# A change to a kernel

A Trainium2 kernel in raw Bass. Each change is traced through the code before it is run; then its result is given, and at the end why.

## The inputs

From the reference program:

~~~python
D_MODEL = 1024
BATCH = 1
SEQ = 512
DEPTH = 1
MEM_LEN = 256
HEAD_DIM = 64
CONV_CH = D_MODEL // 4
ATTN_HEADS = (3 * D_MODEL // 4) // HEAD_DIM
ATTN_WIDTH = ATTN_HEADS * HEAD_DIM
MIX_WIDTH = CONV_CH + ATTN_WIDTH
IN_WIDTH = 2 * CONV_CH + 3 * ATTN_WIDTH
CONV_KERNEL = 31
DILATED_BRANCHES = ((128, 1), (512, 4), (2048, 16))
ROPE_THETA = 10000.0
MEM_HEADS = 4
MEM_HEAD_DIM = D_MODEL // MEM_HEADS
N_GROUPS = 4
EXPERTS_PER_GROUP = 8
N_EXPERTS = N_GROUPS * EXPERTS_PER_GROUP
TOP_K = 2
EXPERT_FF = D_MODEL // 2
DISPATCH_BLOCK = 256
NORM_EPS = 1e-6
LN_EPS = 1e-5
N_HEADS_ATTN = 8
D_ATTN = N_HEADS_ATTN * HEAD_DIM
Q_BLOCK = 128
D_SSM = D_MODEL // 2
SSM_GROUP = 16
N_SSM_GROUPS = D_SSM // SSM_GROUP
SSM_STATE = 64
DT_MIN = 1e-3
DT_MAX = 1e-1
N_EXPERT_GROUPS = 4
N_EXPERTS_2 = N_EXPERT_GROUPS * EXPERTS_PER_GROUP
D_EXPERT = D_MODEL // 4
D_IN_PROJ = 3 * D_ATTN + N_HEADS_ATTN + D_SSM + 2 * D_MODEL
EPS = 1e-6
NEG_INF = -1e30
_drawn_inputs = setup_inputs
def setup_inputs(seed=0):
    out = dict(first_inputs(seed))
    for name, value in second_inputs(seed + 1).items():
        if name != "x":
            out[name + "_2"] = value
    return out
def setup_inputs(seed=0):
    import zlib
    import numpy as np
    out = dict(_drawn_inputs(seed))
    spreads = {}
    factors = {'xattn_norm_g': 4.065,
     'mem_norm_g': 3.891,
     'b_router': 5.224,
     'norm_mix_g_2': 3.472,
     'q_norm_g_2': 8.0,
     'k_norm_g_2': 6.496,
     'ssm_A_re_2': 64.0,
     'ssm_B_re_2': 3.155,
     'ssm_B_im_2': 3.254,
     'b_router_group_2': 28.421,
     'b_router_expert_2': 17.942,
     'b_group': 3.398,
     'norm_ffn_g_2': 5.241}
    for name, (base, spread) in spreads.items():
        noise = np.random.default_rng([zlib.crc32(name.encode()), seed]).standard_normal(out[name].shape)
        drawn = base * np.exp(spread * noise) if base else spread * noise
        out[name] = __import__('jax').numpy.asarray(drawn.astype(out[name].dtype))
    for name, factor in factors.items():
        out[name] = (out[name] * factor).astype(out[name].dtype)
    return out
~~~

## The kernel

This version passes the check below. Parts that the changes do not touch are left out, as marked.

~~~python
import math
from contextlib import ExitStack
import numpy as np
import concourse.bass as bass
from concourse import mybir
P = 128
F32 = mybir.dt.float32
I32 = mybir.dt.int32
ACT = mybir.ActivationFunctionType
ALU = mybir.AluOpType
AX = mybir.AxisListType.X
D = 1024
SEQ = 512
T = SEQ // P
KD = D // P
MEM = 256
MT = MEM // P
# ... lines 18 to 70 left out
def shared_semaphores():
    shared = {}
    total = {}
    for tag, tiles in (("n1", 4), ("n4", 2), ("nm", 4), ("n5", 0), ("n6", 0), ("n7", 0), ("n9", 0)):
# ... lines 75 to 77 left out
        if tag == "n4":
            names = (("sumsq", MT), ("var", 1), ("rstd", 1), ("xn", MT), ("turned", 4))
        if tag == "nm":
# ... lines 81 to 83 left out
        for what, n in names:
            shared[f"{tag}_{what}"] = (f"norm_{what}", total.get(what, 0))
            total[what] = total.get(what, 0) + n
    counts = {}
    for tag, n in (("n1", 0), ("a1", HEADS * T), ("n5", 0), ("x5", MEM_HEADS * T), ("n6", 0), ("n7", 0), ("f2", 8 * T), ("n9", 0)):
        if not n:
            for what, family, m in (("added", "masked", T if tag == "n7" else 2 * T), ("xa", "probs", T),
                                    ("hd", "pT", T), ("ha", "out", 1 if tag == "n7" else T)):
                if tag == "n1" and what in ("added", "xa"):
                    continue
                shared[f"{tag}_{what}"] = (f"attn_{family}", counts.get(family, 0))
                counts[family] = counts.get(family, 0) + m
            continue
        for what in ("scores", "masked", "probs", "turned", "pT", "rden", "pv", "out"):
            if tag == "x5" and what in ("masked", "rden"):
                continue
            shared[f"{tag}_{what}"] = (f"attn_{what}", counts.get(what, 0))
            if what in ("pv", "out"):
                counts[what] = counts.get(what, 0) + {"a1": HEADS // 2, "x5": KD, "f2": H2 // 2}[tag]
            else:
                counts[what] = counts.get(what, 0) + n
    shared["x5_norm"] = ("a1_norm", HEADS * T * 2 // 3)
    shared["x5_max"] = ("a1_sq", HEADS // 2)
    for t in range(T):
        shared[f"xback_{t}"] = (f"x_tile_{t}", 16)
    for family, tags in (("sum", (("g1", 24), ("m4", 12), ("r3", 8), ("q5", 8), ("r5", 8), ("u", 4), ("glu", 4),
                                  ("fox", 12), ("mx", 32), ("r8", 8))),
                         ("out", (("g1", 24), ("m4", 12), ("fox", 12)))):
        base = 0
        for tag, n in tags:
            shared[f"{tag}_{family}"] = (f"dense_{family}", base)
            base += n
    for what, n in (("gexp", 2), ("gshift", 1), ("hmid", 16 * T), ("logits", T), ("onehot", T), ("ranks", T + 1),
                    ("slots", 3), ("table", 2), ("xinit", 16 * T), ("egate", 1), ("gtab", 1), ("gslot", 1)):
        shared[f"{what}9"] = (f"{what}6", n)
    shared["wr9_in"] = ("wr6_in", 16)
    for g in range(NG):
        shared[f"yadd9_{g}"] = (f"yadd6_{g}", 16 * EG)
    for what, family, first, n in (("lt", "sp_exp", 3, T), ("lsum", "k_done", 4, T), ("rowtok", "sp_ang", 1, 1),
                                   ("planned", "sp_tab", 1, 1)):
        shared[f"{what}6"] = (family, first)
        shared[f"{what}9"] = (family, first + n)
    for what, n in (("up", NE), ("silu", NE), ("hready", NE), ("hturned", NE), ("hTready", NE), ("ysum", NE),
                    ("yready", NE), ("xturned", NE // 2), ("xready", NE // 2)):
        shared[f"{what}9"] = (f"{what}6", n)
    for q in range(4):
        shared[f"xg9_{q}"] = (f"xg6_{q}", 16 * NE // 2 // 4)
    for i in range(6):
        shared[f"w9_{i}"] = (f"w6_{i}", (16 if i % 2 else 32) * len(range(i // 2, NE, 3)))
    for slot in range(RING):
        shared[f"w_landed1_{slot}"] = (f"w_landed0_{slot}", 16 * 16 // RING)
    shared["w_used1"] = ("w_used0", 16)
    return shared
# ... lines 137 to 150 left out
def build(nc, a, out):
    es = ExitStack()
    with es:
# ... lines 154 to 156 left out
        def S(name):
            name = RECYCLED.get(name, name)
            name = SHARED.get(name, (name, 0))[0]
            if name not in sems:
                sems[name] = es.enter_context(nc.semaphore(name))
            return sems[name]
        def since(name):
            return SHARED.get(name, (name, 0))[1]
        ps = es.enter_context(nc.psum_tensor("ps", [P, 8, 512], F32))
# ... lines 166 to 198 left out
        def end_stage(name, eng):
            stage_n[name] += 1
            eng.drain().then_inc(S("stage_done"), 1)
            eng.wait_ge(S("stage_done"), 3 * stage_n[name])
        def after_stage(eng, n):
            eng.wait_ge(S("stage_done"), 3 * n)
        def link(name, eng, ins):
            chain_n[name] += 1
            ins.then_inc(S(f"{name}_chain"), 1)
            eng.wait_ge(S(f"{name}_chain"), since(f"{name}_chain") + chain_n[name])
        def accumulate(out_, pairs):
            for i, (l, r) in enumerate(pairs):
                last = nc.tensor.matmul(out_, l, r, start=i == 0, stop=i == len(pairs) - 1)
            return last
        def keep_busy(bank, n):
            for _ in range(n):
                nc.tensor.matmul(ps[:, bank, :].rearrange("p (a n) -> p a n", a=4), ident[:, :],
                                 ident[:, :].unsqueeze(1).to_broadcast([P, 4, P]), start=True, stop=True)
        chunks = []
        def dense(name, w, c0, c1):
            chunks.append((name, w, c0, c1))
# ... lines 220 to 228 stand in the diff
        for nm in ("g0", "g1", "t0", "h0", "t1", "h1"):
            chunks.append((nm, None, 0, 0))
        dense("glu", a["w_glu_2"][0], 0, 512)
        for nm, c0 in (("q", 0), ("k", 512), ("v", 1024)):
            dense(nm, w2i, c0, c0 + 512)
        for c in range(2):
            dense(f"ga{c}", w2i, 2056 + 512 * c, 2568 + 512 * c)
            dense(f"gs{c}", w2i, 3080 + 512 * c, 3592 + 512 * c)
            dense(f"pa{c}", a["w_proj_attn_2"][0], 512 * c, 512 * c + 512)
            dense(f"ps{c}", a["w_proj_ssm_2"][0], 512 * c, 512 * c + 512)
        for c in range(2):
            dense(f"w_out_2{c}", a["w_out_2"][0], 512 * c, 512 * c + 512)
        place = {}
        landed = {}
        for i, (nm, w, c0, c1) in enumerate(chunks):
            part = i >= n_first
            j = i - n_first if part else i
            slot = (j + 2 * part) % RING
            landed[part, slot] = landed.get((part, slot), 0) + (64 if nm in ("t0", "t1") else 16)
            place[nm] = (part, j, slot, w.shape[0] // P if w is not None else 0, c1 - c0, landed[part, slot])
        def weight(nm):
            _, _, slot, kt, w, _ = place[nm]
            return ring[:, slot, 0:kt * w].rearrange("p (k n) -> p k n", k=kt)
        def arrived(pe, nm):
            part, _, slot, _, _, count = place[nm]
            pe.wait_ge(S(f"w_landed{int(part)}_{slot}"), since(f"w_landed{int(part)}_{slot}") + count)
        def place_of(nm):
            return ring[:, place[nm][2], :]
        def load_part(sp, part):
            for i, (nm, w, c0, c1) in enumerate(chunks):
                if (i >= n_first) != part:
                    continue
                _, j, slot, _, _, _ = place[nm]
# ... lines 262 to 269 left out
                hf = int(nm[1]) if w is None else 0
                if w is not None:
                    sp.dma_start(weight(nm), w[:, c0:c1].rearrange("(k p) n -> p k n", p=P)).then_inc(done, 16)
                elif nm[0] == "g":
                    sp.dma_start(place_of(nm), Gm[:, 4096 * hf:4096 * hf + 4096]).then_inc(done, 16)
                elif nm[0] == "h":
                    sp.dma_start(place_of(nm).rearrange("p (a n) -> p a n", n=256),
                                 Hm[:, 8 * hf:8 * hf + 8, :].rearrange("p i (c n) -> p (i c) n", c=2)[:, :, 32:288]
                                 ).then_inc(done, 16)
                else:
                    for s2 in range(4):
                        sp.dma_start(place_of(nm)[32 * s2:32 * s2 + 32, :].rearrange("r (a n) -> r a n", a=2),
                                     Tm[s2, 64 * hf:64 * hf + 64].rearrange("(a r) i q n -> r a (i q n)", a=2)
                                     ).then_inc(done, 16)
                if nm == "u":
# ... lines 285 to 362 left out
        def stage1_pe(pe):
# ... lines 364 to 372 left out
            for g in range(16 + 2):
                if g < 16:
                    f = FT[g]
                    if g == 0:
                        arrived(pe, "in0")
                    elif f % 4 == 0:
                        arrived(pe, f"in{f // 4}")
                    if g >= 6:
                        pe.wait_ge(S("g1_out"), since("g1_out") + g - 5)
                    wv = weight(f"in{f // 4}")
                    last = accumulate(ps[:, g % 6, :], [(wv[:, k, (f % 4) * P:(f % 4) * P + P], hT[:, k, :])
                                                        for k in range(KD)])
                    last.then_inc(S("g1_sum"), 1)
                    if g in (3, 7, 11, 15):
                        pe.wait_ge(S("g1_sum"), since("g1_sum") + g + 1)
                        pe.sem_inc(S("w_used0"), 1)
# ... lines 389 to 397 left out
            for c, w in ((4, 512), (5, 256)):
                arrived(pe, f"in{c}")
                for t in range(T):
                    g = 16 + (c - 4) * T + t
                    pe.wait_ge(S("g1_out"), since("g1_out") + g - 5)
                    last = accumulate(ps[:, g % 6, 0:w], [(hT[:, k, t * P:t * P + P], weight(f"in{c}")[:, k, :])
# ... lines 404 to 408 left out
                pe.sem_inc(S("w_used0"), 1)
            end_stage("pe", pe)
# ... lines 411 to 418 left out
        def stage1_act(act):
# ... lines 420 to 445 left out
            for g in range(24):
# ... lines 447 to 452 left out
                elif g < 16:
# ... lines 454 to 459 left out
                    nc.scalar.copy(raw(f), ps[:, g % 6, :]).then_inc(S("raw_ready"), 1)
                    act.wait_ge(S("raw_ready"), f + 1)
                    act.sem_inc(S("g1_out"), 1)
                else:
                    t, c = (g - 16) % T, (g - 16) // T
                    w = 512 if c == 0 else 256
                    nc.scalar.copy(v1[:, t, c * 512:c * 512 + w], ps[:, g % 6, 0:w]).then_inc(S("g1_out"), 1)
                    if g == 17:
                        act.wait_ge(S("conv_turned"), 1)
                        for i in range(2):
                            nc.scalar.copy(ctok[:, 2 * i:2 * i + 2, :],
# ... lines 471 to 475 left out
            end_stage("act", act)
        def stage1_dve(dve):
# ... lines 478 to 480 left out
            dve.sem_inc(S("halves_set"), 1)
# ... lines 482 to 484 left out
            dve.sem_inc(S("zeros"), 1)
# ... lines 486 to 509 left out
            for c in range(2):
# ... lines 511 to 513 left out
                dve.sem_inc(S("g1_out"), 1)
# ... lines 515 to 554 left out
            rb = lambda nm: row(nm).unsqueeze(1).to_broadcast([P, T, CONV])
# ... lines 556 to 573 left out
            end_stage("dve", dve)
# ... lines 575 to 603 left out
        memx = work[:, 9216:11264].rearrange("p (m n) -> p m n", m=MT)
        memT = work[:, 4096:6144].rearrange("p (k n) -> p k n", k=KD)
# ... lines 606 to 612 left out
        def attn1_pe(pe):
# ... lines 614 to 627 left out
            def memory_turned():
                for t in range(MT):
                    pe.wait_ge(S("n4_xn"), since("n4_xn") + t + 1)
                pe.wait_ge(S("a1_masked"), since("a1_masked") + N1)
                for k in range(KD):
                    for t in range(MT):
                        last = nc.tensor.transpose(ps[:, k // 2, (k % 2) * MEM + t * P:(k % 2) * MEM + t * P + P],
# ... lines 635 to 671 left out
            end_stage("pe", pe)
        def attn1_dve(dve):
            def L(i):
                link("dve", dve, i)
            for i in range(N1 + 5):
# ... lines 677 to 697 left out
                if i == 24:
                    dve.wait_ge(S("n4_sumsq"), since("n4_sumsq") + MT)
                    dve.tensor_scalar(st[:, 8:8 + MT], st[:, 0:MT], 1.0 / D, EPS, ALU.mult, ALU.add).then_inc(
# ... lines 701 to 706 left out
            for b in (1, 3):
                dve.wait_ge(S("n4_turned"), since("n4_turned") + b + 1)
                dve.tensor_tensor(memT[:, 2 * b:2 * b + 2, :], ps[:, b, :].rearrange("p (k n) -> p k n", k=2),
                                  col("mem_g", 2 * b, 2).unsqueeze(2).to_broadcast([P, 2, MEM]), ALU.mult)
# ... lines 711 to 714 left out
            end_stage("dve", dve)
# ... lines 716 to 719 left out
        def attn1_act(act):
            for i in range(N1 + 8):
# ... lines 722 to 738 left out
                if i == 12:
                    act.wait_ge(S("n4_sumsq"), since("n4_sumsq") + MT)
# ... lines 741 to 746 left out
                if i == N1 + 6:
                    for b in (0, 2):
                        act.wait_ge(S("n4_turned"), since("n4_turned") + b + 1)
                        for k in (2 * b, 2 * b + 1):
                            nc.scalar.activation(memT[:, k, :], ps[:, b, (k % 2) * MEM:(k % 2) * MEM + MEM], ACT.Identity,
                                                 scale=col("mem_g", k))
            end_stage("act", act)
        def attn1_pool(pool):
            for j in range(N1):
# ... lines 756 to 758 left out
                if j == 26:
                    norm_pool("n4", MT)
            pool.wait_ge(S("nm_var"), since("nm_var") + 1)
            nc.gpsimd.tensor_tensor(rstd1, var1, halves[:, 0:T], ALU.pow).then_inc(S("nm_rstd"), 1)
        def conv_mix_pe(pe):
            for t in range(T):
                pe.wait_ge(S("nm_xn"), since("nm_xn") + t + 1)
            for k in range(2):
                pe.wait_ge(S("m4_out"), since("m4_out") + 5 + k)
                for t in range(T):
                    last = nc.tensor.transpose(ps[:, 4 + k, t * P:t * P + P], ctok[:, t, k * P:k * P + P], ident[:, :])
                last.then_inc(S("nm_turned"), 1)
        def conv_mix_act(act):
            for k in range(2):
                act.wait_ge(S("nm_turned"), since("nm_turned") + k + 1)
                nc.scalar.activation(hT[:, k, :], ps[:, 4 + k, :], ACT.Identity, scale=col("conv_out_g", k))
        kx = work[:, 6144:8192].rearrange("p (k n) -> p k n", k=KD)
        vx = work[:, 8192:10240].rearrange("p (m n) -> p m n", m=MT)
        A5 = Area(kx_end := 5 * 2048)
        pxT = lambda h: (work[:, 0:1024] if h % 2 else big1[:, 0:1024]).rearrange("p (m q) -> p m q", m=MT)
        qx = work[:, 0:4096].rearrange("p (k n) -> p k n", k=KD)
        def mem_pe(pe):
            for c in range(2):
                arrived(pe, f"w_xk{c}")
                for i in range(4):
                    f = 4 * c + i
                    last = accumulate(ps[:, f, 0:MEM], [(weight(f"w_xk{c}")[:, k, i * P:i * P + P], memT[:, k, :])
                                                        for k in range(KD)])
                    last.then_inc(S("m4_sum"), 1)
# ... lines 788 to 815 stand in the diff
            s5_scalars_dve(dve)
            end_stage("dve", dve)
        Gm = nc.dram_tensor("ssm_g", [P, SS * PAIR], F32).ap()
        Hm = nc.dram_tensor("ssm_h", [P, SS, 2 * 288], F32).ap()
        Tm = nc.dram_tensor("ssm_t", [4, P, 4, 2, 256], F32).ap()
        Km = nc.dram_tensor("ssm_tabs", [P, 3 * SS * CH], F32).ap()
        small = work[:, 10240:12288]
        raw_bc = small[:, 0:1024]
        B_bar = raw_bc[:, 0:512].rearrange("p (c i n) -> p c i n", c=2, n=16)
        C_raw = raw_bc[:, 512:1024].rearrange("p (c i n) -> p c i n", c=2, n=16)
        sc = small[:, 1024:1344].rearrange("p (a b) -> p a b", b=SS)
        pw = small[:, 1344:1632].rearrange("p (c e b) -> p c e b", c=2, b=SS)
        nim = small[:, 1632:1776].rearrange("p (e b) -> p e b", b=SS)
        prv = small[:, 1776:2032].rearrange("p (c e b) -> p c e b", c=2, b=SS)
        tab_cs = work[:, 0:2 * SS * CH].rearrange("p (a s n) -> p a s n", a=2, n=CH)
        tab_r = junk2[:, :].rearrange("p (s n) -> p s n", n=CH)
        by_quad = lambda v: v.rearrange("p (f q) n -> p q f n", q=4)
        B_mask = spare[:, 7168:8192].rearrange("p (c i h n) -> p c i h n", c=2, i=SS, h=2)
        H_buf = spare[:, 3072:5376].rearrange("p (a f c e h n) -> p a f c e h n", a=2, f=2, c=2, e=9, h=2)
        H_tmp = spare[:, 5376:6528].rearrange("p (a f e n) -> p a f e n", a=4, f=2, e=9)
        G_tmp = work[:, 4096:5120].rearrange("p (a f e n) -> p a f e n", a=4, f=2, e=8)
        B_tmp = spare[:, 5376:6400].rearrange("p (a i n) -> p a i n", a=4, n=16)
# ... lines 838 to 852 left out
        def s5_scalars_dve(dve):
# ... lines 854 to 859 left out
            dve.sem_inc(S("sp_ra"), 1)
            L(dve.tensor_tensor(v(2), ai, v(0), ALU.mult))
            sin_cos_dve(dve, v(2), v(4), v(5), v(6), True)
            dve.sem_inc(S("sp_ang"), 1)
# ... lines 864 to 887 left out
            dve.sem_inc(S("sp_tab"), 1)
# ... lines 889 to 891 left out
            dve.sem_inc(S("tab_sin"), 1)
# ... lines 893 to 923 left out
            dve.sem_inc(S("sp_done"), 1)
        def s5_matrices_pool(pool):
# ... lines 926 to 952 left out
                for h, r in enumerate(halves):
                    op(nc.gpsimd.tensor_copy(B_mask[r, c, :, h, :], B_bar[r, c]))
            settle()
            for u in range(8):
                Q, f0 = u // 2, 2 * (u % 2)
                sh = [P, 2, 9, 16]
                cr, ci = (by_quad(C_raw[:, c])[:, Q, f0:f0 + 2, :].unsqueeze(2).to_broadcast(sh) for c in range(2))
                are, nai = (w.rearrange("p e (f q) -> p q f e", q=4)[:, Q, f0:f0 + 2, :].unsqueeze(3).to_broadcast(sh)
                            for w in (pw[:, 0], nim))
                settle()
                op(tt(H_tmp[:, 0], cr, are, ALU.mult))
                op(tt(H_tmp[:, 1], ci, nai, ALU.mult))
                op(tt(H_tmp[:, 2], cr, nai, ALU.mult))
                op(tt(H_tmp[:, 3], ci, are, ALU.mult))
                settle()
                if u >= 2:
                    pool.wait_ge(S(f"h_out{u % 2}"), 16 * (u // 2))
                for h, r in enumerate(halves):
                    op(tt(H_buf[r, u % 2, :, 0, :, h, :], H_tmp[r, 0], H_tmp[r, 1], ALU.add))
                    op(tt(H_buf[r, u % 2, :, 1, :, h, :], H_tmp[r, 2], H_tmp[r, 3], ALU.subtract))
                settle()
# ... lines 974 to 987 stand in the diff
                    pool.wait_ge(S("n5_turned"), since("n5_turned") + T)
                    op(nc.gpsimd.memset(xn_flat, 0.0))
                sh = [P, 2, 8, 16]
                br, bi = (by_quad(B_bar[:, c])[:, Q, f0:f0 + 2, :].unsqueeze(2).to_broadcast(sh) for c in range(2))
                are, aim = (prv[:, c].rearrange("p e (f q) -> p q f e", q=4)[:, Q, f0:f0 + 2, :].unsqueeze(3).to_broadcast(sh)
                            for c in range(2))
                settle()
                op(tt(G_tmp[:, 0], br, are, ALU.mult))
                op(tt(G_tmp[:, 1], bi, aim, ALU.mult))
                op(tt(G_tmp[:, 2], br, aim, ALU.mult))
                op(tt(G_tmp[:, 3], bi, are, ALU.mult))
                settle()
                area = (spare[:, 3072:7168] if u < 4 else xn_flat)[:, 1024 * (u % 4):1024 * (u % 4) + 1024].rearrange(
                    "p (f c e h n) -> p f c e h n", f=2, c=2, e=8, h=2)
                for h, r in enumerate(halves):
                    op(tt(area[r, :, 0, :, h, :], G_tmp[r, 0], G_tmp[r, 1], ALU.subtract))
                    op(tt(area[r, :, 1, :, h, :], G_tmp[r, 2], G_tmp[r, 3], ALU.add))
                settle()
                pool.sem_inc(S("g_ready"), 1)
            for q in range(4):
                if q:
# ... lines 1009 to 1026 left out
                    pe.wait_ge(S("ks_ready"), 2 * q)
                for f in range(4):
                    for c in range(2):
                        last = nc.tensor.matmul(ps[32 * f:32 * f + 32, 7, 0:256],
                                                B_mask[:, c, q + 4 * f, :, :].rearrange("p h n -> p (h n)"),
                                                Hq[:, f, c, :], start=c == 0, stop=c == 1)
                last.then_inc(S("k_done"), 1)
        def s5_turned_act(act, n):
            i = pair_of(n)
            act.wait_ge(S("gt_turned"), n + 1)
            nc.scalar.copy(G_of(n), ps[:, 6, :]).then_inc(S("gt_out"), 1)
            act.wait_ge(S("gt_out"), n + 1)
            act.dma_start(Gm[:, PAIR * i:PAIR * i + PAIR], G_of(n)).then_inc(S(f"g_out{n % 2}"), 16)
        def s5_kernel_dve(dve, q):
            dve.wait_ge(S("k_done"), q + 1)
            dve.tensor_copy(KS[:, q, 32:256], ps[:, 7, 32:256]).then_inc(S("ks_ready"), 1)
            dve.scalar_tensor_tensor(KS[:, q, 0:32], col("eye32", 0, 32), col("ssm_d", q), ps[:, 7, 0:32], ALU.mult,
                                     ALU.add).then_inc(S("ks_ready"), 1)
        NX = MEM_HEADS * T
        XSCALE = (D // MEM_HEADS) ** -0.5
        def xattn_pe(pe):
            pe.wait_ge(S("n5_hd"), since("n5_hd") + T)
# ... lines 1049 to 1054 stand in the diff
                    last.then_inc(S("q5_sum"), 1)
                pe.wait_ge(S("q5_sum"), since("q5_sum") + 4 * (c + 1))
                pe.sem_inc(S("w_used0"), 1)
            end_stage("pe", pe)
            for i in range(NX + 2):
                if i < NX:
                    h, t = i // T, i % T
                    if i >= 2:
                        pe.wait_ge(S("x5_probs"), since("x5_probs") + i - 1)
                    accumulate(ps[:, i % 2, 0:MEM], [(qx[:, 2 * h + e, t * P:t * P + P], kx[:, 2 * h + e, :])
                                                     for e in range(2)]).then_inc(S("x5_scores"), 1)
                j = i - 2
                if j >= 0 and j % T == T - 1:
                    h = j // T
                    pe.wait_ge(S("x5_pT"), since("x5_pT") + j + 1)
                    for e in range(2):
                        if h >= 1:
                            pe.wait_ge(S("x5_out"), since("x5_out") + 2 * h - 1 + e)
                        accumulate(ps[:, 4 + e, :], [(vx[:, m, (2 * h + e) * P:(2 * h + e + 1) * P], pxT(h)[:, m, :])
                                                     for m in range(MT)]).then_inc(S("x5_pv"), 1)
                if i < NX:
                    s5_turn_pe(pe, i)
                j = i - 1
                if 0 <= j < NX:
# ... lines 1079 to 1081 left out
                    for m in range(MT):
                        last = nc.tensor.transpose(ps[:, 2 + j % 2, m * P:m * P + P], pr(j)[:, m * P:m * P + P], ident[:, :])
                    last.then_inc(S("x5_turned"), 1)
            end_stage("pe", pe)
        def xattn_act(act):
# ... lines 1087 to 1090 left out
            end_stage("act", act)
            for i in range(NX + 2):
                if 1 <= i <= NX:
                    s5_turned_act(act, i - 1)
                if i < NX:
# ... lines 1096 to 1098 left out
                    nc.scalar.activation(pr(i)[:, 0:MEM], ps[:, i % 2, 0:MEM], ACT.Exp, bias=nmax[:, i:i + 1], scale=-1.0,
                                         accum_out=den[:, i:i + 1]).then_inc(S("x5_probs"), 1)
                if i >= 2 and (i - 2) % T == T - 1:
                    h = (i - 2) // T
                    for e in range(2):
                        act.wait_ge(S("x5_pv"), since("x5_pv") + 2 * h + e + 1)
                        nc.scalar.copy(hT[:, 2 * h + e, :], ps[:, 4 + e, :]).then_inc(S("x5_out"), 1)
            for b in range(2):
                act.wait_ge(S(f"g_out{b}"), 16 * SS // 2)
            end_stage("act", act)
        def xattn_dve(dve):
            end_stage("dve", dve)
            for i in range(NX + 2):
                j = i - 2
                if j >= 0:
# ... lines 1114 to 1117 left out
                    dve.tensor_copy(pxT(h)[:, :, t * P:t * P + P],
                                    ps[:, 2 + j % 2, 0:MEM].rearrange("p (m q) -> p m q", m=MT)).then_inc(S("x5_pT"), 1)
                if i < NX:
                    dve.wait_ge(S("x5_scores"), since("x5_scores") + i + 1)
                    dve.tensor_reduce(nmax[:, i:i + 1], ps[:, i % 2, 0:MEM], AX, ALU.min).then_inc(S("x5_max"), 1)
                    dve.wait_ge(S("x5_probs"), since("x5_probs") + i + 1)
                    link("dve", dve, dve.reciprocal(rden[:, 16 + i:17 + i], den[:, i:i + 1]))
                    dve.tensor_scalar(pr(i)[:, 0:MEM], pr(i)[:, 0:MEM], rden[:, 16 + i:17 + i], None,
# ... lines 1126 to 1128 left out
            end_stage("dve", dve)
# ... lines 1130 to 1157 left out
        def resnorm_pe(r, n, src, names, part, m=None):
# ... lines 1159 to 1181 left out
                if t < 2:
                    pe.wait_ge(S(f"{n}_added"), since(f"{n}_added") + T + 2 + t)
                else:
                    pe.wait_ge(S(f"onehot{m}"), since(f"onehot{m}") + t - 1)
                nc.tensor.matmul(logit_tile(t), LT[:, t % 2, :], col("sum36", 0, NG + NE), start=True,
                                 stop=True).then_inc(S(f"lsum{m}"), 1)
            pe = nc.tensor
            for b, nm in enumerate(names):
                arrived(pe, nm)
                for t in range(T):
                    for k in range(KD):
                        last = nc.tensor.matmul(ps[:, b * T + t, :], src(k)[:, t * P:t * P + P], weight(nm)[:, k, :],
                                                start=k == 0, stop=k == KD - 1)
                        if m and b and t >= 2 and k == 1:
                            logits(t - 2)
                        if m and b and t >= 2 and k == 3:
                            lsum(t - 2)
                        if b and t and k == 5:
                            turn(t - 1)
                    last.then_inc(S(r + "_sum"), 1)
                pe.wait_ge(S(r + "_sum"), since(r + "_sum") + T * (b + 1))
# ... lines 1203 to 1209 stand in the diff
                lsum(3)
        def logit_tile(t):
            return ps[:, 5 + t % 2, 64 + 64 * (t // 2):64 + 64 * (t // 2) + NG + NE]
        def turn_rows(t):
            for k in range(KD):
                last = nc.tensor.transpose(ps[:, 2 * (t % 2) + k // 4, (k % 4) * P:(k % 4) * P + P],
                                           xn[:, t, k * P:k * P + P], ident[:, :])
            return last
        def half_x(t, hf, channels):
            if not channels:
                return xn[:, t, 512 * hf:512 * hf + 512], x[:, t, 512 * hf:512 * hf + 512]
            return in_chunks(xn_tile(t))[:, 4 * hf:4 * hf + 4, :], by_channel(x_tile(t))[:, 4 * hf:4 * hf + 4, :]
        def scale_act(n, t, channels):
            nc.scalar.wait_ge(S(f"{n}_rstd"), since(f"{n}_rstd") + t + 1)
            o, i = half_x(t, 1, channels)
            nc.scalar.activation(o, i, ACT.Identity, scale=st[:, 16 + t:17 + t]).then_inc(S(f"{n}_xa"), 1)
        def scale_dve(n, t, channels):
            nc.vector.wait_ge(S(f"{n}_rstd"), since(f"{n}_rstd") + t + 1)
            o, i = half_x(t, 0, channels)
            nc.vector.tensor_scalar(o, i, st[:, 16 + t:17 + t], None, ALU.mult).then_inc(S(f"{n}_xn"), 1)
        def turned_act(n, t, gain):
# ... lines 1231 to 1240 left out
        def resnorm_act(r, n, gain, m=None):
# ... lines 1242 to 1248 left out
                                     accum_out=st[:, 8 * b + t:8 * b + t + 1]).then_inc(S(f"{n}_sumsq"), 1)
            def keep_logits(t):
                act.wait_ge(S(f"logits{m}"), since(f"logits{m}") + t + 1)
                if t >= 2:
                    act.wait_ge(S(f"lsum{m}"), since(f"lsum{m}") + t - 1)
                nc.scalar.activation(LT[:, t % 2, :], ps[:, 4, t * P:t * P + P], ACT.Identity,
                                     bias=col("route_c1" if m == 6 else "route_c2")).then_inc(S(f"lt{m}"), 1)
            for i in range(T):
                square(i)
            for t in range(T):
                if m and t >= 2:
                    keep_logits(t - 2)
                if t:
                    turned_act(n, t - 1, gain)
                square(T + t)
                scale_act(n, t, m)
                if m:
                    act.wait_ge(S(f"{n}_xn"), since(f"{n}_xn") + t + 1)
                    act.wait_ge(S(f"{n}_xa"), since(f"{n}_xa") + t + 1)
                    act.dma_start(hmid[t * P:t * P + P, :], xn[:, t, :]).then_inc(S(f"hmid{m}"), 16)
                    if t < 3:
# ... lines 1270 to 1276 stand in the diff
                nc.scalar.activation(tg[:, :, 4:8], tg[:, :, 4:8], ACT.Exp).then_inc(S(f"gexp{m}"), 1)
                nc.scalar.activation(tg[:, :, 24:25], tg[:, :, 24:25], ACT.Exp).then_inc(S(f"gexp{m}"), 1)
                act.dma_start(acc(m)[3 * P:SEQ, :], x[:, 3, :]).then_inc(S(f"xinit{m}"), 16)
        def resnorm_pool(n, t0=0, t1=T):
            for t in range(t0, t1):
                nc.gpsimd.wait_ge(S(f"{n}_var"), since(f"{n}_var") + t + 1)
                nc.gpsimd.tensor_tensor(st[:, 16 + t:17 + t], st[:, 12 + t:13 + t], halves[:, 0:1], ALU.pow).then_inc(
                    S(f"{n}_rstd"), 1)
        def resnorm_dve(r, n, gain, m=None):
            dve = nc.vector
            def L(i):
                link("dve", dve, i)
            def add(i):
                t, b = i % T, i // T
                dve.wait_ge(S(r + "_sum"), since(r + "_sum") + i + 1)
                xs = x[:, t, b * 512:b * 512 + 512]
                if r == "r8":
                    dve.scalar_tensor_tensor(xs, xs, fn(t), ps[:, i, :], ALU.mult, ALU.add).then_inc(S(f"{n}_added"), 1)
                elif r == "r3":
                    dve.scalar_tensor_tensor(xs, ps[:, i, :], rstd1[:, t:t + 1], xs, ALU.mult, ALU.add).then_inc(
                        S(f"{n}_added"), 1)
# ... lines 1298 to 1352 left out
        def ranks_pe(m):
# ... lines 1354 to 1360 left out
            accumulate(ps[:, 5, 0:NE], [(ones[:, :], both[:, u, :]) for u in range(T)]).then_inc(S(f"ranks{m}"), 1)
# ... lines 1362 to 1369 left out
        def slots_dve(m):
# ... lines 1371 to 1399 left out
            dve.sem_inc(S(f"rowtok{m}"), 1)
# ... lines 1401 to 1427 left out
        def late_dve(m, piece):
# ... lines 1429 to 1432 left out
            if piece == 0:
# ... lines 1434 to 1439 left out
                dve.sem_inc(S(f"gshift{m}"), 1)
# ... lines 1441 to 1480 left out
            elif piece == 3:
# ... lines 1482 to 1487 left out
                dve.sem_inc(S(f"slots{m}"), 1)
# ... lines 1489 to 1497 left out
            else:
# ... lines 1499 to 1506 left out
                dve.sem_inc(S(f"planned{m}"), 1)
# ... lines 1508 to 1515 left out
        def moe_route_pool(pool, m, w):
            after_stage(pool, STAGES_TO_MOE1 if m == 6 else STAGES_TO_MOE2)
            pool.dma_start(RT[:, 0:512], w).then_inc(S(f"wr{m}_in"), 16)
            resnorm_pool(f"n{m}")
# ... lines 1520 to 1528 left out
        def step(eng):
            eng.sem_inc(S("steps"), 1)
# ... lines 1531 to 1553 left out
        def up_matmuls(bank, xT, up, ff):
            hw = ff // 2
            for k in range(KD):
                for hf in range(2):
                    last = nc.tensor.matmul(ps[64 * hf:64 * hf + 64, bank, 0:ff].rearrange("p (w n) -> p w n", w=2),
# ... lines 1559 to 1561 left out
        def turn_h(bank, h, ff):
            for c in range(ff // 2 // P):
                last = nc.tensor.transpose(ps[:, bank, c * P:c * P + P], by_chunk(h, ff)[:, c, :], ident[:, :])
            return last
        def down_matmuls(bank, hT_, down, ff):
            nch = ff // 2 // P
            for i in range(2 * nch):
                for hf in range(2):
                    last = nc.tensor.matmul(ps[64 * hf:64 * hf + 64, bank, :],
# ... lines 1571 to 1574 left out
        def moe_pe(pe, m, ff, places):
# ... lines 1576 to 1582 left out
            pe.sem_inc(S(f"over{m}_upsum"), 2)
            pe.sem_inc(S(f"over{m}_ysum"), 2)
# ... lines 1585 to 1618 left out
        def moe_act(act, m, ff, places, w_down):
# ... lines 1620 to 1622 left out
            for i in range(NE + lag):
# ... lines 1624 to 1628 left out
                if i == 0:
                    n("gtab", 1)
                    nc.scalar.copy(gslot[:, 0:NE], ps[:, 7, 0:NE]).then_inc(S(f"gslot{m}"), 1)
# ... lines 1632 to 1715 left out
        def moe_sp(sp, m, wa, wb, wc, ff, places):
# ... lines 1717 to 1726 left out
            if places == 3:
                sp.wait_ge(S("w_used0"), since("w_used0") + 14)
# ... lines 1729 to 1733 left out
                sp.wait_ge(S("w_used0"), since("w_used0") + 15)
                load_down(0)
                sp.wait_ge(S("w_used0"), since("w_used0") + 16)
# ... lines 1737 to 1760 left out
        def over_pe(pe, m, ff, places):
# ... lines 1762 to 1789 left out
            end_stage("pe", pe)
        def over_act(act, m, ff):
# ... lines 1792 to 1795 left out
            act.sem_inc(S(f"over{m}_yready"), 2)
# ... lines 1797 to 1811 left out
            end_stage("act", act)
        def over_dve(dve, m, ff, gain):
# ... lines 1814 to 1840 left out
            end_stage("dve", dve)
        def over_pool(pool, m):
            pairs = pool.value_load(n_blk[0:1, 0:1], min_val=0, max_val=NOV // 2)
            pool.sem_inc(S(f"over{m}_added"), 1)
            with pool.Fori(0, NOV // 2) as i:
                with pool.If(i < pairs):
# ... lines 1847 to 1862 left out
                    for p in range(2):
# ... lines 1864 to 1867 left out
                        pool.sem_inc(S(f"over{m}_added"), 1)
# ... lines 1869 to 1875 left out
            pool.sem_inc(S("pool_over"), 1)
# ... lines 1877 to 1993 left out
        def s5_pe(pe):
            pe.wait_ge(S("n7_hd"), since("n7_hd") + T)
            pe.wait_ge(S("n7_ha"), since("n7_ha") + 1)
            arrived(pe, "u")
            hs = hT[:, :, :].rearrange("p k (c s) -> p k s c", s=STEPS)
            for s2 in range(4):
                for k in range(KD):
                    for q in range(2):
                        last = nc.tensor.matmul(ps[64 * q:64 * q + 64, s2, :], hs[:, k, 2 * s2 + q, :],
                                                weight("u")[:, k, :], start=k == 0, stop=k == KD - 1)
                last.then_inc(S("u_sum"), 1)
            pe.wait_ge(S("u_sum"), since("u_sum") + 4)
            pe.sem_inc(S("w_used1"), 1)
            pe.wait_ge(S("wf_in"), 16)
            accumulate(ps[0:H2, 4, :], [(wfv[:, k, :], hT[:, k, :]) for k in range(KD)]).then_inc(S("f_sum"), 1)
# ... lines 2009 to 2015 left out
            for hf in range(2):
                arrived(pe, f"g{hf}")
# ... lines 2018 to 2020 left out
                for i in range(8):
                    for c in range(2):
                        last = accumulate(ps[:, 2 * hf + c, CH * i:CH * i + CH],
# ... lines 2024 to 2026 left out
                pe.sem_inc(S("w_used1"), 1)
            for hf in range(2):
                arrived(pe, f"t{hf}")
                arrived(pe, f"h{hf}")
# ... lines 2031 to 2047 left out
                pe.sem_inc(S("w_used1"), 2)
# ... lines 2049 to 2054 left out
        def s5_act(act):
            for s2 in (0, 2):
                act.wait_ge(S("u_sum"), since("u_sum") + s2 + 1)
                nc.scalar.copy(U2[:, :, s2, :], ps[:, s2, :].rearrange("p (i n) -> p i n", n=32)).then_inc(S("u_out"), 1)
            act.wait_ge(S("f_sum"), 1)
            nc.scalar.copy(fbuf[0:H2, 0, :], ps[0:H2, 4, :]).then_inc(S("f_out"), 1)
# ... lines 2061 to 2063 left out
            for hf in range(2):
                for b in range(2):
                    act.wait_ge(S("y_sum"), 2 * hf + b + 1)
                    nc.scalar.copy(Yst[:, hf, :, 2 * b:2 * b + 2, :].rearrange("p t i n -> p i t n"),
# ... lines 2068 to 2070 left out
                for b in range(2):
                    act.wait_ge(S("yt_sum"), 2 * hf + b + 1)
                    nc.scalar.copy(ysT[:, 2 * hf:2 * hf + 2, :].rearrange("p h (c t) -> p t h c", t=STEPS)[:, 4 * b:4 * b + 4],
                                   ps[:, 2 * hf + b, :].rearrange("p (t h c) -> p t h c", t=4, h=2)).then_inc(S("ysT_out"), 1)
            gelu_tanh(act, 1)
        def s5_turned_u(eng, b):
# ... lines 2077 to 2079 left out
            else:
                nc.scalar.copy(dst, ps[:, 4 + b, :]).then_inc(S("ut_act"), 1)
        def s5_dve(dve):
# ... lines 2083 to 2099 left out
            for hf in range(2):
# ... lines 2101 to 2130 left out
                dve.sem_inc(S("x_ready"), 2)
# ... lines 2132 to 2135 left out
        def glu_pe(pe):
            arrived(pe, "glu")
            for hf in range(2):
                pe.wait_ge(S("gelu"), hf + 1)
                for f in range(NU):
                    for k in (2 * hf, 2 * hf + 1):
                        last = nc.tensor.matmul(ps[:, 4 + f, :], weight("glu")[:, k, f * P:f * P + P], gl_a[:, k, :],
# ... lines 2143 to 2187 left out
        def fox_in_pe(pe):
            def tokens(c, nm, t):
                g = 4 * c + t
                bank = g if g < 8 else g - 4
# ... lines 2192 to 2195 left out
                accumulate(ps[:, bank, :], [(hT[:, k, t * P:t * P + P], weight(nm)[:, k, :]) for k in range(KD)]
# ... lines 2197 to 2207 left out
            for t in range(T):
                if t == 0:
                    arrived(pe, "q")
                tokens(0, "q", t)
                if t == 0:
                    pe.wait_ge(S("glu_sum"), since("glu_sum") + NU)
                    pe.sem_inc(S("w_used1"), 1)
            for t in range(T):
                if t == 0:
                    arrived(pe, "k")
                tokens(1, "k", t)
                if t == 0:
                    pe.wait_ge(S("fox_sum"), since("fox_sum") + 4)
                    pe.sem_inc(S("w_used1"), 1)
            for t in range(T):
                if t == 0:
                    arrived(pe, "v")
# ... lines 2225 to 2230 left out
                if t == 0:
                    pe.wait_ge(S("fox_sum"), since("fox_sum") + 8)
                    pe.sem_inc(S("w_used1"), 1)
                if t < 2:
                    turn(t)
        def fox_in_act(act):
# ... lines 2237 to 2241 left out
            for g in range(11):
                act.wait_ge(S("fox_sum"), since("fox_sum") + g + 1)
                if g < 8:
# ... lines 2245 to 2248 left out
                    nc.scalar.copy(qk[:, g, :], ps[:, g, :]).then_inc(S("fox_out"), 1)
                else:
                    if g == 8:
                        act.wait_ge(S("glu_done"), NU)
                    nc.scalar.copy(v2[:, g - 8, :], ps[:, g - 4, :]).then_inc(S("fox_out"), 1)
# ... lines 2254 to 2270 left out
        def fox_in_dve(dve):
# ... lines 2272 to 2281 left out
            dve.sem_inc(S("halves64_set"), 1)
# ... lines 2283 to 2325 left out
        def fox_pe(pe):
            for i in range(2, N2 + 6):
                j = i - 4
                if 0 <= j < N2:
                    if j == 0:
                        pe.wait_ge(S("fox_out"), since("fox_out") + 11)
                        pe.wait_ge(S("fox_sum"), since("fox_sum") + 12)
                        pe.sem_inc(S("w_used1"), 1)
# ... lines 2334 to 2422 left out
        def fox_act(act):
            for i in range(N2 + 8):
                if i == 4:
                    act.wait_ge(S("fox_sum"), since("fox_sum") + 12)
                    nc.scalar.copy(v2[:, 3, :], ps[:, 7, :]).then_inc(S("fox_out"), 1)
# ... lines 2428 to 2440 left out
                if i >= 15 and (i - 15) % 8 == 0:
                    hp = (i - 15) // 8
                    act.wait_ge(S("f2_pv"), since("f2_pv") + hp + 1)
                    nc.scalar.copy(oT[:, hp, :], ps[:, 6 + hp % 2, :]).then_inc(S("f2_out"), 1)
        mixT = wk_(2048, KD, SEQ)
        sg = wk_(6144, 8, SEQ)
        def mix_first(pe, i):
            if i == 0:
                arrived(pe, "ga0")
            pe.wait_ge(S("f2_masked"), since("f2_masked") + N2 - 3 + i)
            accumulate(ps[:, i, :], [(weight("ga0")[:, k, i * P:i * P + P], hT[:, k, :]) for k in range(KD)]
                       ).then_inc(S("mx_sum"), 1)
        def mix2_pe(pe):
            for c in range(2):
                for b, (nm, src, kt) in enumerate((("ga", hT, KD), ("gs", hT, KD), ("pa", oT, 4), ("ps", ysT, 4))):
# ... lines 2456 to 2461 left out
                    arrived(pe, f"{nm}{c}")
                    for i in range(4):
# ... lines 2464 to 2467 left out
                        accumulate(ps[:, 4 * (b % 2) + i, :], [(weight(f"{nm}{c}")[:, k, i * P:i * P + P], src[:, k, :])
                                                               for k in range(kt)]).then_inc(S("mx_sum"), 1)
                        if i == 0 and (c or b):
                            pe.wait_ge(S("mx_sum"), since("mx_sum") + 16 * c + 4 * b)
                            pe.sem_inc(S("w_used1"), 1)
            pe.wait_ge(S("mx_sum"), since("mx_sum") + 32)
            pe.sem_inc(S("w_used1"), 1)
            end_stage("pe", pe)
            pe.wait_ge(S("mx_mixed"), KD)
        def mix2_act(act):
# ... lines 2478 to 2484 left out
            end_stage("act", act)
        def mix2_dve(dve):
# ... lines 2487 to 2493 left out
            end_stage("dve", dve)
# ... lines 2495 to 2522 left out
        def _(pe):
# ... lines 2524 to 2528 left out
            resnorm_pe("r3", "n5", lambda k: hT[:, k, :], ["w_out0", "w_out1"], 0)
            xattn_pe(pe)
            resnorm_pe("r5", "n6", lambda k: hT[:, k, :], ["w_xo0", "w_xo1"], 0, 6)
# ... lines 2532 to 2548 left out
        def _(act):
# ... lines 2550 to 2553 left out
            resnorm_act("r3", "n5", "xattn_g")
            xattn_act(act)
            resnorm_act("r5", "n6", "moe_g", 6)
# ... lines 2557 to 2568 left out
        def _(dve):
# ... lines 2570 to 2572 left out
            resnorm_dve("r3", "n5", "xattn_g")
            xattn_dve(dve)
            resnorm_dve("r5", "n6", "moe_g", 6)
# ... lines 2576 to 2605 left out
def host_arrays(i):
# ... lines 2607 to 2671 left out
    for n in ("x", "mem", "positions", "w_in", "w_out", "w_xq", "w_xk", "w_xv", "w_xo",
# ... lines 2673 to 2687 left out
~~~

## The check

Each version is built for the chip and then run in the instruction-level simulator with its race detector on. The run must end, and the outputs must be finite and agree with the reference within bounds. A version can fail by a data race, a semaphore race, a deadlock, NaN or inf, wrong values, a read of memory that it has not written, or a refusal by the build. The simulator fills memory that was never written with NaN and refuses most reads of bytes that still belong to an earlier tile. The race detector takes semaphore waits and drains, with what follows from them, as order. Queue order serves between TensorE's matmuls and transposes, except in the row-tile case below; on another engine it does not order a compute instruction's write after an earlier compute instruction's read, whatever the distance. It also counts as data races, when nothing orders them, two engines on one PSUM bank and 32-partition quadrant, reads included; two matmuls from different row tiles of one tiling mode into one bank and quadrant; and two Pool instructions in which different Q7 cores both read or both write the same 16 partitions, the cores being counted from each operand's start partition. A wait on an engine's compute instruction covers its earlier compute instructions. Most reads of SBUF or PSUM bytes last written under another tensor's name are refused, padding included.

## Change 1, to the kernel above

~~~diff
--- before.py
+++ after.py
@@ -220,9 +220,9 @@
         w_in = a["w_in"][0]
         for c in range(6):
             dense(f"in{c}", w_in, 512 * c, min(512 * c + 512, IN1))
-        for nm in ("w_xk", "w_xv", "w_out", "w_xq", "w_xo"):
-            for c in range(2):
-                dense(f"{nm}{c}", a[nm][0], 512 * c, 512 * c + 512)
+        for nm, c in (("w_xk", 0), ("w_xk", 1), ("w_xv", 0), ("w_out", 0), ("w_out", 1), ("w_xv", 1),
+                      ("w_xq", 0), ("w_xq", 1), ("w_xo", 0), ("w_xo", 1)):
+            dense(f"{nm}{c}", a[nm][0], 512 * c, 512 * c + 512)
         n_first = len(chunks)
         w2i = a["w_in_2"][0]
         dense("u", w2i, 1544, 2056)
@@ -788,28 +788,36 @@
                 pe.wait_ge(S("m4_sum"), since("m4_sum") + 4 * (c + 1))
                 pe.sem_inc(S("w_used0"), 1)
             conv_mix_pe(pe)
-            for c in range(2):
-                arrived(pe, f"w_xv{c}")
-                for t in range(MT):
-                    g = 8 + 2 * c + t
-                    pe.wait_ge(S("m4_out"), since("m4_out") + g - 7)
-                    last = accumulate(ps[:, g - 8, :], [(memT[:, k, t * P:t * P + P], weight(f"w_xv{c}")[:, k, :])
-                                                        for k in range(KD)])
-                    last.then_inc(S("m4_sum"), 1)
-                pe.wait_ge(S("m4_sum"), since("m4_sum") + 8 + 2 * (c + 1))
+            arrived(pe, "w_xv0")
+            for t in range(MT):
+                pe.wait_ge(S("m4_out"), since("m4_out") + t + 1)
+                memory_values(t, 0, t)
+            pe.wait_ge(S("m4_sum"), since("m4_sum") + 10)
+            pe.sem_inc(S("w_used0"), 1)
+            end_stage("pe", pe)
+        def memory_values(bank, c, t):
+            accumulate(ps[:, bank, :], [(memT[:, k, t * P:t * P + P], weight(f"w_xv{c}")[:, k, :]) for k in range(KD)]
+                       ).then_inc(S("m4_sum"), 1)
+        def later_values_pe(pe, t):
+            if t == 0:
+                arrived(pe, "w_xv1")
+            pe.wait_ge(S("n5_added"), since("n5_added") + T + t + 1)
+            memory_values(4 + t, 1, t)
+            if t:
+                pe.wait_ge(S("m4_sum"), since("m4_sum") + 12)
                 pe.sem_inc(S("w_used0"), 1)
-            end_stage("pe", pe)
+        def keep_values(act, g):
+            c, t = (g - 8) // 2, g % 2
+            act.wait_ge(S("m4_sum"), since("m4_sum") + g + 1)
+            nc.scalar.copy(vx[:, t, c * 512:c * 512 + 512], ps[:, t + 4 * c, :]).then_inc(S("m4_out"), 1)
         def mem_act(act):
             s5_scalars_act(act)
-            for g in range(12):
+            for g in range(8):
                 act.wait_ge(S("m4_sum"), since("m4_sum") + g + 1)
-                if g < 8:
-                    nc.scalar.copy(kx[:, g, :], ps[:, g, 0:MEM]).then_inc(S("m4_out"), 1)
-                    if g == 7:
-                        conv_mix_act(act)
-                else:
-                    c, t = (g - 8) // 2, g % 2
-                    nc.scalar.copy(vx[:, t, c * 512:c * 512 + 512], ps[:, g - 8, :]).then_inc(S("m4_out"), 1)
+                nc.scalar.copy(kx[:, g, :], ps[:, g, 0:MEM]).then_inc(S("m4_out"), 1)
+            conv_mix_act(act)
+            for g in (8, 9):
+                keep_values(act, g)
             end_stage("act", act)
         zeros = work[:, WORK - D:WORK]
         def mem_dve(dve):
@@ -974,14 +982,12 @@
                 pool.dma_start(by_quad(Hm)[:, Q, f0:f0 + 2, :],
                                spare[:, 3072 + 1152 * (u % 2):4224 + 1152 * (u % 2)].rearrange("p (f n) -> p f n", f=2)
                                ).then_inc(S(f"h_out{u % 2}"), 16)
-            resnorm_pool("n5", 0, 1)
+            resnorm_pool("n5")
             for b in range(2):
                 pool.wait_ge(S(f"h_out{b}"), 16 * 4)
             pool.wait_ge(S("m4_sum"), since("m4_sum") + 12)
             for u in range(8):
                 Q, f0 = u // 2, 2 * (u % 2)
-                if 1 <= u < T:
-                    resnorm_pool("n5", u, u + 1)
                 if u < 4:
                     op(nc.gpsimd.memset(spare[:, 3072 + 1024 * u:4096 + 1024 * u], 0.0))
                 if u == 4:
@@ -1049,6 +1055,8 @@
             pe.wait_ge(S("n5_ha"), since("n5_ha") + T)
             for c in range(2):
                 arrived(pe, f"w_xq{c}")
+                if c:
+                    pe.wait_ge(S("m4_out"), since("m4_out") + 12)
                 for i in range(4):
                     last = accumulate(ps[:, 4 * c + i, :], [(weight(f"w_xq{c}")[:, k, i * P:i * P + P], hT[:, k, :])
                                                             for k in range(KD)])
@@ -1203,7 +1211,11 @@
                 pe.sem_inc(S(f"w_used{part}"), 1)
             if m:
                 logits(2)
+            if r == "r3":
+                later_values_pe(pe, 0)
             turn(3)
+            if r == "r3":
+                later_values_pe(pe, 1)
             if m:
                 lsum(2)
                 logits(3)
@@ -1270,7 +1282,11 @@
                         act.dma_start(acc(m)[t * P:t * P + P, :], x[:, t, :]).then_inc(S(f"xinit{m}"), 16)
             if m:
                 keep_logits(2)
+            if r == "r3":
+                keep_values(act, 10)
             turned_act(n, 3, gain)
+            if r == "r3":
+                keep_values(act, 11)
             if m:
                 keep_logits(3)
                 act.wait_ge(S(f"gshift{m}"), since(f"gshift{m}") + 1)
~~~

### Trace

1. The hunks in order.
 - Chunk list: the same ten chunks, now w_xk0, w_xk1, w_xv0, w_out0, w_out1, w_xv1, w_xq0 and so on. Ring slots and `landed` counts follow.
 - `mem_pe`, `mem_act`: only `w_xv0` is used in the memory stage (banks 0, 1). New helpers `memory_values`, `later_values_pe` (banks 4, 5) and `keep_values` (writes `vx`) use `m4_sum`, `m4_out`, `n5_added`, `w_used0`.
 - Pool: all four `n5` rstd steps come before the wait on `m4_sum` + 12.
 - `xattn_pe`: for c = 1, a wait on `m4_out` + 12.
 - `resnorm_pe`: for r3, later values around `turn(3)`.
 - `resnorm_act`: for r3, `keep_values` 10 and 11 around `turned_act(n, 3, gain)`.

2. Chunk order against use. Part 0 has 6 + 10 = 16 chunks, as before. PE uses in0 to in5, w_xk0, w_xk1, w_xv0, then w_out0 and w_out1 in `resnorm_pe`, then w_xv1 in `later_values_pe`, then w_xq. This is the list order. Each use is followed by one `w_used0` increment, also in that order: two in the loop over `names`, and one under `if t:`. `place` and `landed` are computed from the list, so `arrived` follows. The part-0 total remains 16 chunks, so `shared[f"w_landed1_{slot}"]` still has the right base. The loader's own waits are in left-out lines 262 to 269.

3. Memory stage banks. For t = 0, `pe.wait_ge(S("m4_out"), since("m4_out") + t + 1)` waits for the copy of `kx` group 0, which read bank 0. For t = 1 it waits for group 1, bank 1. `conv_mix_pe` uses banks 4 and 5. `keep_values(act, 8)` gives c = 0, t = 0, bank 0; g = 9 gives bank 1. Sums 9 and 10 are waited for with g + 1. No bank is overwritten before its reader has finished.

4. Late values, banks. In r3, group i = 4·b + t sits in bank i. `later_values_pe(pe, 0)` overwrites bank 4, which DVE's `add(4)` reads. The wait is `n5_added` + 4 + 0 + 1 = 5, the fifth add if the adds run in order of i; their loop is left out. Bank 5 takes 6. `turn_rows` uses only banks 0 to 3. `keep_values` 10 gives c = 1, t = 0, bank 4; 11 gives bank 5. The bank indices agree.

5. Names and operands. The helpers are closures of `build` and are called only after their definitions have run. The new matmuls take SBUF operands and write 512 fp32 columns, which is one bank. ScalarE copies PSUM to SBUF, which is legal.

6. `vx` and `memT`. The late write is work 8192 + 1024·t + 512, 512 wide, inside `vx`. `memT` (work 4096 to 6144) must now survive until the late matmuls. `G_tmp` covers work 4096 to 5120, and Pool writes it only after `pool.wait_ge(S("m4_sum"), since("m4_sum") + 12)`. Does that count still mean the twelfth memory sum? This needs the semaphore's real identity.

7. Semaphore identity. `shared_semaphores` has, for family "sum", `(("g1", 24), ("m4", 12), ("r3", 8), ("q5", 8), ...` with `shared[f"{tag}_{family}"] = (f"dense_{family}", base)`. So `m4_sum` and `r3_sum` are one semaphore, `dense_sum`. The bases are g1 0, m4 24, r3 36, q5 44. These fixed bases assume that all 12 memory increments come before the first r3 increment. The diff does not touch this table.

8. Running `dense_sum` by hand.
 - Stage 1 posts 16 + 8 = 24.
 - The key groups post 8: value 32.
 - `memory_values(0, 0, 0)` and `memory_values(1, 0, 1)` post 2: value 34. `pe.wait_ge(S("m4_sum"), since("m4_sum") + 10)` asks 24 + 10 = 34, and passes.
 - `end_stage("pe", pe)`, then `resnorm_pe("r3", ...)`.
 - b = 0, t = 0..3: each `last.then_inc(S(r + "_sum"), 1)` takes the value to 35, 36, 37, 38.
 - PE then reaches `pe.wait_ge(S(r + "_sum"), since(r + "_sum") + T * (b + 1))` = 36 + 4 = 40.
 The semaphore holds 38.

9. Can anything else raise it by 2? The other users of the family are q5, r5, u, glu, fox, mx and r8. The printed increments of q5, u, glu, fox and mx are matmul completions on PE. The r5 and r8 increments come from the same `resnorm_pe` line. All lie later in PE's own program. The two missing memory increments are in `later_values_pe`, reached only after the loop over `names`. PE is waiting for increments that are behind its own wait. The stop depends on no timing.

10. Did a printed wait fail sooner? DVE's `add(0)` asks 37, which is met by the third r3 sum instead of the first, and `add(1)` asks 38, met by the fourth. Both pass late, after their own banks are complete, since TensorE completes matmuls in program order per the Trainium skill's TensorE page. `add(2)` asks 39 and stops. No read comes ahead of its data there.

11. Pool's wait on `m4_sum` + 12 asks 36, and r3's second sum already meets that, while `memT` is still wanted by the late matmuls. Does this make a race first? Before that wait stands `resnorm_pool("n5")`, which waits on `n5_var` for t = 0 to 3. ScalarE's `square(T + t)` supplies the second-half sums of squares, and those belong to the x halves that `add(4)` and later update. They need r3 sums that PE never issues. The steps producing `n5_var` are left out, but row statistics over both halves cannot all come with `add(2)` stopped. Pool therefore stays ahead of `G_tmp`, and the early wait is not exercised.

12. `m4_out` shares `dense_out` with g1 (base 0) and fox (base 36). No r3 group uses that family, and fox comes much later, so moving its last two increments breaks no base there. The `xattn_pe` wait asks 24 + 12 = 36, consistent, but it is not reached.

13. Weighing. Banks, ring order and operands hold. The shared base of `r3_sum` does not: PE asks for 40 where at most 38 can be posted before it proceeds, on every schedule. DVE, ScalarE and Pool then stand behind PE. The possible race on `memT` lies beyond this point. The forecast is a hang in the first half of the r3 projection.

Verdict before the run: it deadlocks (chance of passing: 3 in 100).

### Result

The version deadlocked.

~~~text
DeadlockException: Deadlock detected!
simulate(): machine quiescent with 12 timeline(s) still parked — deadlock:
  Core 0: PE waits for an instruction of its own.
  The program has branches, so an instruction said to be still to come may never run.
  Core 0: PE is stuck at I-1435 (EventSemaphore, just before kernel.py:1201): dense_sum (Sem147) is 38 and must be >= 40. PE I-1444 (Matmult, kernel.py:1201) would add 1, but comes 8 instructions after this wait, on the same engine; 81 more instructions would add to it.
  Core 0: ACT is stuck at I-6329 (EventSemaphore, just before kernel.py:1260): attn_masked (Sem158) is 50 and must be >= 51. DVE I-8381 (TensorScalarPtr, kernel.py:1312) would add 1, but DVE is stuck at it; 57 more instructions would add to it.
  Core 0: DVE is stuck at I-8381 (TensorScalarPtr, kernel.py:1312): dense_sum (Sem147) is 38 and must be >= 39. PE I-14
~~~

## Trying a fix

Steps 7 and 8 found this: PE's `dense_sum` is 38 and must be >= 40, because r3's base 36 counts two postponed memory sums. DVE's wait for 39 and ACT's `attn_masked` wait for 51 follow. The message is cut after DVE's part. The late pair needs its own base after r3.

~~~diff
--- before.py
+++ after.py
@@ -107,5 +107,5 @@
     for t in range(T):
         shared[f"xback_{t}"] = (f"x_tile_{t}", 16)
-    for family, tags in (("sum", (("g1", 24), ("m4", 12), ("r3", 8), ("q5", 8), ("r5", 8), ("u", 4), ("glu", 4),
+    for family, tags in (("sum", (("g1", 24), ("m4", 10), ("r3", 8), ("mv", 2), ("q5", 8), ("r5", 8), ("u", 4), ("glu", 4),
                                   ("fox", 12), ("mx", 32), ("r8", 8))),
                          ("out", (("g1", 24), ("m4", 12), ("fox", 12)))):
@@ -805,9 +805,9 @@
             memory_values(4 + t, 1, t)
             if t:
-                pe.wait_ge(S("m4_sum"), since("m4_sum") + 12)
+                pe.wait_ge(S("mv_sum"), since("mv_sum") + 2)
                 pe.sem_inc(S("w_used0"), 1)
         def keep_values(act, g):
             c, t = (g - 8) // 2, g % 2
-            act.wait_ge(S("m4_sum"), since("m4_sum") + g + 1)
+            act.wait_ge(S("mv_sum" if c else "m4_sum"), since("mv_sum") + t + 1 if c else since("m4_sum") + g + 1)
             nc.scalar.copy(vx[:, t, c * 512:c * 512 + 512], ps[:, t + 4 * c, :]).then_inc(S("m4_out"), 1)
         def mem_act(act):
@@ -986,5 +986,5 @@
             for b in range(2):
                 pool.wait_ge(S(f"h_out{b}"), 16 * 4)
-            pool.wait_ge(S("m4_sum"), since("m4_sum") + 12)
+            pool.wait_ge(S("mv_sum"), since("mv_sum") + 2)
             for u in range(8):
                 Q, f0 = u // 2, 2 * (u % 2)
~~~

The order becomes g1 24, memory 10, r3 8, late memory 2, so r3 starts at 34, `mv` at 42 and q5 still at 44. PE, ACT and Pool now wait for the real late sums, 43 and 44, which also protects `memT` from `G_tmp`. The risk is a left-out wait on the old memory count, a loader rule tied to chunk names, or a left-out writer of `memT`. The printed counts agree, so a pass is likely. Chance of passing: 80 in 100.

The patched version passed the check.

The passing run bears out bases 34, 42 and 44 and leaves no second fault showing in the check; it was not run on a chip. The patch cures the fault and gives up no part of the change. `memory_values` still posts under the name `m4_sum`, which is right only because both names mean `dense_sum`; naming `mv_sum` there for c = 1 would be clearer. No run tested the Pool hunk alone. The printed message breaks off inside DVE's part, not after it.

## Why change 1 failed

A wait on a fixed base in a shared semaphore counts every increment of the earlier names. Each of these must be able to come without that wait having passed, and an increment that the wait does not count must not be able to take the place of a counted one, as when it is ordered after the wait or after the counted ones. Here the count of 40 took in two memory sums that stand behind the wait in PE's program order. Before the change, all the memory sums ended in the memory stage, ahead of r3. A chip would hang too: the wait precedes, on one engine, the increments that could still meet it, and the Trainium skill's page on debugging hangs lists unsatisfiable semaphore waits as a cause.

The trace in hindsight. Steps 7 to 9 decided it. Step 10 holds as well: DVE stands at 39. Step 9 overstates one point: it counts the increments of glu and fox among the printed ones, but the lines that hold them are left out. Its conclusion stands, since the message says that PE waits for an instruction of its own. Step 4 took the order of the adds on trust, with their loop left out; DVE's wait for 39 with the count at 38 fits that order.

Step 11's second fault, Pool's `m4_sum` + 12 being met by r3 sums while `memT` is still needed, was kept from happening by the hang. That reading rested on left-out `n5_var` lines and was not run. The patched version does not have the fault: Pool waits for `mv_sum` + 2, which is 42 + 2 = 44. Step 12 holds: the patched version keeps `m4_out` at 12 and passes. Step 2 left the loader's waits open; the patched version keeps the same `w_used0` order and passes.

To carry over. When increments move past those of another name, list every name that shares their semaphore and recount each wait. The increments that a wait counts must be able to come without it, and no other increment may take the place of one of them.
